# A change to a kernel

A Trainium2 kernel in Tile for eight cores. Each change is traced through the code before it is run; then its result is given, and at the end why.

## The inputs

From the reference program:

~~~python
D_MODEL = 1024
BATCH = 1
SEQ = 256
DEPTH = 2
CHUNK = 64
Q_BLOCK = 128
HEAD_DIM = 64
FOX_HEADS = 8
FOX_DIM = FOX_HEADS * HEAD_DIM
GLA_HEADS = 4
GLA_DK = 64
GLA_DV = 128
GLA_QK = GLA_HEADS * GLA_DK
GLA_V = GLA_HEADS * GLA_DV
GLA_RANK = 16
GLA_TAU = 16.0
MIX_WIDTH = FOX_DIM + GLA_V
IN_COLS = 3 * FOX_DIM + FOX_HEADS + 2 * GLA_QK + 2 * GLA_V + GLA_RANK
S5_GROUP = 16
S5_GROUPS = D_MODEL // S5_GROUP
S5_STATE = 64
D_FF = 2816
N_EXPERTS = 8
TOP_K = 2
EXPERT_FF = 2816
N_EVEN = (DEPTH + 1) // 2
N_ODD = DEPTH // 2
EPS = 1e-6
kernel_name = "fox_gla_s5_moe_adaln_hybrid"
~~~

The reference program's inputs, by name, type and shape, before any split over the cores:

~~~text
x: bfloat16 [1, 256, 1024]
c: bfloat16 [1, 1024]
e_norm_mix: bfloat16 [1, 1024]
e_mod_mix_w: bfloat16 [1, 1024, 3072]
e_mod_mix_b: bfloat16 [1, 3072]
e_w_in: bfloat16 [1, 1024, 3096]
e_fox_fb: bfloat16 [1, 8]
e_gla_w2: bfloat16 [1, 16, 256]
e_gla_b2: bfloat16 [1, 256]
e_gla_norm: bfloat16 [1, 128]
e_w_o: bfloat16 [1, 1024, 1024]
e_norm_ffn: bfloat16 [1, 1024]
e_mod_ffn_w: bfloat16 [1, 1024, 3072]
e_mod_ffn_b: bfloat16 [1, 3072]
e_ffn_gate: bfloat16 [1, 1024, 2816]
e_ffn_up: bfloat16 [1, 1024, 2816]
e_ffn_down: bfloat16 [1, 2816, 1024]
o_norm_mix: bfloat16 [1, 1024]
o_mod_mix_w: bfloat16 [1, 1024, 3072]
o_mod_mix_b: bfloat16 [1, 3072]
o_w_in: bfloat16 [1, 1024, 1024]
o_lam_re: bfloat16 [1, 64, 64]
o_lam_im: bfloat16 [1, 64, 64]
o_log_dt: bfloat16 [1, 64]
o_b_re: bfloat16 [1, 64, 64, 16]
o_b_im: bfloat16 [1, 64, 64, 16]
o_c_re: bfloat16 [1, 64, 16, 64]
o_c_im: bfloat16 [1, 64, 16, 64]
o_d_skip: bfloat16 [1, 1024]
o_w_glu: bfloat16 [1, 1024, 1024]
o_w_o: bfloat16 [1, 1024, 1024]
o_norm_ffn: bfloat16 [1, 1024]
o_mod_ffn_w: bfloat16 [1, 1024, 3072]
o_mod_ffn_b: bfloat16 [1, 3072]
o_router: bfloat16 [1, 1024, 8]
o_exp_gate: bfloat16 [1, 8, 1024, 2816]
o_exp_up: bfloat16 [1, 8, 1024, 2816]
o_exp_down: bfloat16 [1, 8, 2816, 1024]
final_norm: bfloat16 [1024]
~~~

## The kernel

This version passes the check below. Parts that the changes do not touch are left out, as marked.

~~~python
import math
import numpy as np
import concourse.bass as bass
from concourse import mybir
ALL = ("core_a", "core_b", "hbm")
GROUPS = [list(range(8))]
EPS = 1e-6
L = 8
NCH = 32
def input_shard_spec():
    col = (None, ALL)
    return {
        "e_norm_mix": col, "e_norm_ffn": col, "o_norm_mix": col, "o_norm_ffn": col,
        "o_d_skip": col, "final_norm": (ALL,),
        "e_w_o": (None, None, ALL), "o_w_in": (None, None, ALL),
        "o_w_glu": (None, None, ALL), "o_w_o": (None, None, ALL),
        "e_ffn_gate": (None, None, ALL), "e_ffn_up": (None, None, ALL),
        "e_ffn_down": (None, ALL, None),
        "e_fox_fb": col,
        "o_lam_re": (None, ALL, None), "o_lam_im": (None, ALL, None), "o_log_dt": col,
        "o_b_re": (None, ALL, None, None), "o_b_im": (None, ALL, None, None),
        "o_c_re": (None, ALL, None, None), "o_c_im": (None, ALL, None, None),
# ... lines 23 to 26 left out
def kernel(tc, ins, outs):
    nc = tc.nc
    dt = mybir.dt
    f32, f16, bf16, i32 = dt.float32, dt.float16, dt.bfloat16, dt.int32
    A = mybir.ActivationFunctionType
    O = mybir.AluOpType
    X = mybir.AxisListType
    V, S, G, T, SP = nc.vector, nc.scalar, nc.gpsimd, nc.tensor, nc.sync
    uid = [0]
    def nm(p="t"):
        uid[0] += 1
        return f"{p}{uid[0]}"
    pid = SP.partition_id()
    import contextlib
    with contextlib.ExitStack() as stack:
# ... lines 42 to 44 left out
        rxp = stack.enter_context(tc.sbuf_pool(name="rx", bufs=2))
# ... lines 46 to 48 left out
        def open_pool(name, side="left", bufs=1):
            st = contextlib.ExitStack()
            pools[name] = (st, st.enter_context(tc.sbuf_pool(name=name, bufs=bufs, side=side, reuse_waits="tile")))
            return pools[name][1]
        def close_pool(name):
            pools[name][0].close()
        phase = [None]
        def C(shape, d=f32, n="c"):
            x = nm(n)
            return cp.tile(shape, d, name=x, tag=x)
        def W(shape, d=f32, tag=None):
            x = nm("w")
            return phase[0].tile(shape, d, name=x, tag=tag or x)
        def PS(tag, d=f32, cols=512):
            return psp.tile([128, cols], d, name=nm("ps"), tag=tag)
        def mm(out, lhsT, rhs, start, stop):
            return T.matmul(out, lhsT=lhsT, rhs=rhs, start=start, stop=stop, skip_group_check=True)
        def table(name):
            S.preload_act_table_set(name)
        act = S.activation
        def raw(t):
            return t[:].bitcast(dt.uint16) if t.dtype == f16 else t[:]
        def broadcast(pairs):
            with tc.collective(replica_groups=GROUPS, shared_outs=[d[:] for d, _ in pairs], sems=len(pairs)) as cc:
                ns = [cc.remote_dma_broadcast_einops(raw(d), raw(s_), remote_sem=cc.sems[i],
                                                     repeat="R p f -> S p R f")
                      for i, (d, s_) in enumerate(pairs)]
                for i, (d, _) in enumerate(pairs):
                    cc.wait_inc(cc.sems[i], ns[i], acquire=[d[:]])
        WL = 264
        def exchange(mh, ml):
            hh = rxp.tile([128, 8, mh.shape[1]], f16, name=nm("hh"), tag="rxh")
            hl = rxp.tile([128, 8, ml.shape[1]], f16, name=nm("hl"), tag="rxl")
            broadcast([(hh, mh), (hl, ml)])
            return hh, hl
        def alltoall(src, dst):
            with tc.collective(replica_groups=GROUPS, shared_outs=[dst[:]], sems=1) as cc:
                n = cc.remote_dma_broadcast_einops(dst[:], src[:], remote_sem=cc.sems[0],
                                                   rearrange="R P S F -> S P R F")
                cc.wait_inc(cc.sems[0], n, acquire=[dst[:]])
# ... lines 89 to 92 left out
        def P(pool, shape, d=f32):
            x = nm("p")
            return pool.tile(shape, d, name=x, tag=x)
        def Q5(shape, d=f32, tag=None):
            x = nm("q")
            return (pools["ffn"][1] if "ffn" in pools else ffnw).tile(shape, d, name=x, tag=tag or x)
        def S5(shape, d=f32, tag=None):
            x = nm("s")
            return s5p.tile(shape, d, name=x, tag=tag or x)
        table("natural_log_exp_and_others")
        win = ins["e_w_in"][0]
        def load_mod_w(name):
            w = mwp.tile([128, 8, 3, 128], bf16, name=nm("mw"), tag="mw")
            b = C([128, 3], bf16)
            h = (w, b, name)
            for s in range(2):
                load_mod_slice(h, s)
            SP.dma_start(out=b[:], in_=ins[name + "_b"][0].rearrange("(s n) -> n s", s=3)[bass.ds(pid * 128, 128), :])
            return h
        def load_mod_slice(h, s):
            w, _, name = h
            SP.dma_start(out=w[:, :, s, :], in_=ins[name + "_w"][0, :, bass.ds(pid * 128 + s * 1024, 128)]
                         .rearrange("(k p) n -> p k n", p=128))
        def vec(name):
            v = C([128, 1], bf16)
            ap = ins[name][:] if name == "final_norm" else ins[name][0]
            SP.dma_start(out=v[:], in_=ap.unsqueeze(1))
            return v
        def load_win(dst, off, n):
            SP.dma_start(out=dst, in_=win[:, bass.ds(off, n)].rearrange("(k p) n -> p k n", p=128))
        def load_sq(dst, name):
            SP.dma_start(out=dst[:], in_=ins[name][0].rearrange("(k p) n -> p k n", p=128))
        def hold(dst, after):
            V.tensor_copy(out=dst, in_=after)
# ... lines 127 to 160 left out
        BA = Q5([128, 2, L, 4, 32], f16)
        CA = S5([128, 2, 4, L + 1, 32], f16)
        BB = Q5([128, 2, 4, 32], f16)
        KT = S5([128, L, 128], f16)
# ... lines 165 to 171 left out
        onesb = C([128, 128], bf16)
        V.memset(onesb[:], 1.0)
        c32 = W([128, 8])
        V.tensor_copy(out=c32[:], in_=ccol[:])
        ce = W([128, 8])
        V.tensor_scalar(out=ce[:], in0=c32[:], scalar1=-80.0, scalar2=None, op0=O.max)
# ... lines 178 to 183 left out
        V.tensor_copy(out=sc16[:, :, 0], in_=sc32[:])
        V.tensor_tensor(out=sc16[:, :, 1], in0=sc32[:], in1=sc16[:, :, 0], op=O.subtract)
        def mods_mm(h):
            w, b, _ = h
            p = PS("m")
            for s in range(2):
                for k in range(8):
                    mm(p[:, 2 * s:2 * s + 2], w[:, k, s, :], sc16[:, k, :], k == 0, k == 7)
            return p
        def mods_fin(h, p, normw):
            _, b, _ = h
            b1 = C([128, 1])
            V.tensor_scalar(out=b1[:], in0=b[:, 1:2], scalar1=1.0, scalar2=None, op0=O.add)
            t = C([128, 2])
            V.tensor_reduce(out=t[:], in_=p[:, 0:4].rearrange("p (s h) -> p s h", h=2), axis=X.X, op=O.add)
            a = C([128, 1])
            V.scalar_tensor_tensor(out=a[:], in0=t[:, 1:2], scalar=b1[:], in1=normw[:], op0=O.add, op1=O.mult)
            m = C([128, 1])
            V.tensor_tensor(out=m[:], in0=t[:, 0:1], in1=b[:, 0:1], op=O.add)
            return m, a
        def gate_mm(h):
            w, b, _ = h
            p = PS("m")
            for k in range(8):
                mm(p[:, 0:2], w[:, k, 2, :], sc16[:, k, :], k == 0, k == 7)
            return p
        def gate_fin(h, p):
            m = C([128, 1])
            V.tensor_reduce(out=m[:], in_=p[:, 0:2], axis=X.X, op=O.add)
            V.tensor_tensor(out=m[:], in0=m[:], in1=h[1][:, 2:3], op=O.add)
            return m
        def hilo2(mh, ml, src, scale=None):
            if scale is None:
                S.copy(out=mh[:], in_=src)
                V.tensor_tensor(out=ml[:, 0:256], in0=src, in1=mh[:], op=O.subtract)
            else:
                act(out=mh[:], in_=src, func=A.Copy, scale=scale)
                V.scalar_tensor_tensor(out=ml[:, 0:256], in0=src, scalar=scale, in1=mh[:], op0=O.mult,
                                       op1=O.subtract)
        def rstd_of(out, ss, n):
            act(out=out, in_=ss, func=A.Ln, scale=1.0 / n, bias=epsc[64:128, :])
            act(out=out, in_=out, func=A.Exp, scale=-0.5)
        def rstd_small(out, ss, n):
            V.tensor_scalar(out=out, in0=ss, scalar1=1.0 / n, scalar2=EPS, op0=O.mult, op1=O.add)
            G.tensor_tensor(out=out, in0=out, in1=nhalf[:], op=O.pow)
        wz = C([128, 512], bf16)
        V.memset(wz[:], 0.0)
        def warm(n, tag="m"):
            p = PS(tag) if n else None
            for _ in range(n):
                mm(p[:], wz[:, 0:128], wz[:], True, True)
# ... lines 235 to 238 left out
        V.scalar_tensor_tensor(out=sq2[:], in0=xfull[:, 1, :], scalar=1.0, in1=xfull[:, 1, :],
                               op0=O.mult, op1=O.mult, accum_out=ssx[:, 1:2])
# ... lines 241 to 244 left out
        V.tensor_copy(out=identb[:], in_=ident[:])
# ... lines 246 to 258 left out
        V.tensor_scalar(out=h32[:], in0=pt[:, 0:256], scalar1=a_mix[:], scalar2=m_mix[:], op0=O.mult, op1=O.add)
        V.tensor_tensor(out=ml1[:], in0=h32[:], in1=mh1[:], op=O.subtract)
# ... lines 261 to 267 left out
        iota = C([128, 128])
        G.iota(iota[:], pattern=[[1, 128]], base=0, channel_multiplier=0,
               allow_small_or_imprecise_dtypes=True)
        trib = C([128, 128], bf16)
# ... lines 272 to 275 left out
        def load_two(dst, src):
            for two in range(2):
                SP.dma_start(out=dst[two * 64:two * 64 + 64], in_=src[two])
# ... lines 279 to 308 left out
        V.tensor_copy(out=xT[:], in_=ptx[:, 0:256])
        identh = C([128, 128], f16)
        V.tensor_copy(out=identh[:], in_=ident[:])
# ... lines 312 to 317 left out
        BAT = S5([128, 2 * L, 128], f16)
        def shift_cols(ml, m):
            V.tensor_copy(out=ml[:, 256:257], in_=m[:, 0:1])
            V.tensor_tensor(out=ml[:, 257:258], in0=m[:, 0:1], in1=ml[:, 256:257], op=O.subtract)
        def proj(p, wt, rows, h, n=256):
            for i in range(2):
                for k in range(8):
                    mm(p[0:rows, 0:n], wt[:, k, 0:rows], h[i][:, k, 0:n], i == 0 and k == 0, i == 1 and k == 7)
# ... lines 326 to 328 left out
        S.copy(out=glr[:, 0, :], in_=pC[0:16, 0:256])
        V.tensor_tensor(out=glr[:, 1, :], in0=pC[0:16, 0:256], in1=glr[:, 0, :], op=O.subtract)
# ... lines 331 to 341 left out
        V.tensor_scalar(out=gc[g6, :], in0=pC[g6, 0:256], scalar1=-80.0, scalar2=None, op0=O.max)
        act(out=lat[g6, :], in_=pL[g6, 0:256], func=A.Abs, bias=b2[g6, :])
        act(out=lat[g6, :], in_=lat[g6, :], func=A.Exp, scale=-1.0)
        V.tensor_scalar(out=la[g6, :], in0=pL[g6, 0:256], scalar1=b2[g6, :], scalar2=0.0, op0=O.add, op1=O.min)
# ... lines 346 to 348 left out
        V.tensor_tensor(out=la[g6, :], in0=la[g6, :], in1=lat[g6, :], op=O.subtract)
        act(out=lt[f1, :], in_=pC[f1, 0:256], func=A.Abs, bias=fb[f1, :])
        V.tensor_tensor_scan(out=bcum[g6, :], data0=onesr[g6, :], data1=la[g6, :], initial=0.0,
                             op0=O.mult, op1=O.add)
        act(out=lt[f1, :], in_=lt[f1, :], func=A.Exp, scale=-1.0)
        act(out=lt[f1, :], in_=lt[f1, :], func=A.Ln, bias=1.0)
        NK = 4 * (L + 1)
        NB = 4 * NCH
# ... lines 357 to 366 left out
        TWO_PI_HI, TWO_PI_LO, MAGIC = 6.28125, 2 * math.pi - 6.28125, 12582912.0
        def reduce_angle(t, n):
            qf_ = Q5([128, n])
            G.tensor_scalar(out=qf_[:], in0=t, scalar1=1.0 / (2 * math.pi), scalar2=MAGIC, op0=O.mult, op1=O.add)
            G.tensor_scalar(out=qf_[:], in0=qf_[:], scalar1=-MAGIC, scalar2=None, op0=O.add)
            qh = Q5([128, n])
            for c in (-TWO_PI_HI, -TWO_PI_LO):
                G.tensor_scalar(out=qh[:], in0=qf_[:], scalar1=c, scalar2=None, op0=O.mult)
                G.tensor_add(t, t, qh[:])
            G.tensor_scalar(out=t, in0=t, scalar1=3.1415925, scalar2=-3.1415925, op0=O.min, op1=O.max)
# ... lines 377 to 396 left out
        V.tensor_scalar(out=nref[g6, 0:3], in0=bcum[g6, 63:192:64], scalar1=-T16, scalar2=None, op0=O.mult)
        V.tensor_scalar(out=pref[g6, 0:3], in0=bcum[g6, 63:192:64], scalar1=T16, scalar2=None, op0=O.mult)
        V.tensor_scalar(out=lf[f1, :], in0=pC[f1, 0:256], scalar1=fb[f1, :], scalar2=0.0, op0=O.add, op1=O.min)
# ... lines 400 to 407 left out
        BIG = 1e26
        kf = W([64, 256], f16)
        V.tensor_tensor(out=lf[f1, :], in0=lf[f1, :], in1=lt[f1, :], op=O.subtract)
# ... lines 411 to 414 left out
        V.tensor_tensor(out=qg[g6, 256:384], in0=eq[g6, 256:384], in1=pA[g6, 128:256], op=O.mult)
        V.tensor_tensor(out=kg[g6, 256:384], in0=ek[g6, 256:384], in1=pB[g6, 0:128], op=O.mult)
        act(out=qf[:], in_=pA[0:64, 0:256], func=A.Copy, scale=0.125)
        S.copy(out=kf[:], in_=pB[0:64, 0:256])
        V.tensor_tensor_scan(out=cum[f1, :], data0=onesr[f1, :], data1=lf[f1, :], initial=0.0,
                             op0=O.mult, op1=O.subtract)
        chi, clo = W([128, 256], f16), W([128, 256], f16)
        V.tensor_scalar(out=chi[f1, :], in0=cum[f1, :], scalar1=0.0625, scalar2=None, op0=O.mult)
        V.scalar_tensor_tensor(out=clo[f1, :], in0=cum[f1, :], scalar=0.0625, in1=chi[f1, :], op0=O.mult,
                               op1=O.subtract)
# ... lines 425 to 461 left out
        V.tensor_tensor(out=aT[:, 0:256], in0=pG[:, 0:256], in1=mc[:], op=O.mult)
        V.tensor_tensor(out=aT[:, 256:384], in0=pG[:, 256:384], in1=mc[:, 0:128], op=O.mult)
# ... lines 464 to 473 left out
        V.tensor_tensor(out=sg[g6, :], in0=eg[g6, :], in1=gc[g6, :], op=O.mult)
# ... lines 475 to 492 left out
        V.tensor_copy(out=pTs[:], in_=pT[:, 0:384])
        mix = W([128, 256])
        V.scalar_tensor_tensor(out=mix[g6, :], in0=pO[g6, 0:256], scalar=gn[g6, :], in1=sg[g6, :],
                               op0=O.mult, op1=O.mult)
        pF = PS("g")
        mm(pF[0:64, 0:256], vf[:, 0, :], pTs[:, 0:256], True, False)
        mm(pF[0:64, 128:256], vf[:, 1, :], pTs[:, 256:384], False, True)
        V.tensor_tensor(out=mix[g6, :], in0=mix[g6, :], in1=rg[g6, :], op=O.mult)
        m_ffn, a_ffn = mods_fin(mw_ffn, pmf, nw_ffn)
        V.memset(ml2[:, 258:WL], 0.0)
        shift_cols(ml2, m_ffn)
        S.copy(out=mh2[g6, :], in_=mix[g6, :])
        S.copy(out=mh2[0:64, :], in_=pF[0:64, 0:256])
        V.tensor_tensor(out=ml2[g6, 0:256], in0=mix[g6, :], in1=mh2[g6, :], op=O.subtract)
        V.tensor_tensor(out=ml2[0:64, 0:256], in0=pF[0:64, 0:256], in1=mh2[0:64, :], op=O.subtract)
        warm(2, "u")
        pgmix, pms5 = gate_mm(mw_mix), mods_mm(mw_s5)
# ... lines 510 to 532 left out
        V.tensor_scalar(out=trig[:, 1, :], in0=shalf[:], scalar1=-2.0, scalar2=1.0, op0=O.mult, op1=O.add)
# ... lines 534 to 538 left out
        def tables():
            for h in range(2):
                V.tensor_copy(out=cc2[:, h, :], in_=trig[:, 1, NK:])
            V.tensor_copy(out=ss2[:, 0, :], in_=trig[:, 0, NK:])
            V.tensor_scalar(out=ss2[:, 1, :], in0=trig[:, 0, NK:], scalar1=-1.0, scalar2=None, op0=O.mult)
            V.tensor_copy(out=rho[:], in_=mag[:, :, L:L + 1].to_broadcast([128, 4, NCH]))
            V.memset(rho[:, :, 0:1], 0.0)
        def norm_message(a, shm, early=False):
            mh, ml = C([128, 260 if early else 256], f16), C([128, WL], f16)
            sqt = C([128, 256], bf16)
            act(out=mh[:, 0:256], in_=xT[:], func=A.Copy, scale=a[:])
            V.tensor_tensor(out=sqt[:], in0=xT[:], in1=xT[:], op=O.mult)
            pss = PS("m")
            for i in range(2):
                mm(pss[:, i:i + 1], sqt[:, i * 128:(i + 1) * 128], onesb[:, 0:1], True, True)
            V.memset(ml[:, 256:WL], 0.0)
            if shm is not None:
                shift_cols(ml, shm)
            V.tensor_copy(out=mh[:, 256:260].bitcast(f32) if early else ml[:, 260:264].bitcast(f32), in_=pss[:, 0:2])
            V.scalar_tensor_tensor(out=ml[:, 0:256], in0=xT[:], scalar=a[:], in1=mh[:, 0:256], op0=O.mult,
                                   op1=O.subtract)
            return mh, ml
        def rstd_bcast(rx, early=False):
            ss = C([128, 2])
            V.tensor_reduce(out=ss[:], in_=(rx[0][:, :, 256:260] if early else rx[1][:, :, 260:264]).bitcast(f32).rearrange("p r i -> p i r"),
                            axis=X.X, op=O.add)
            r = C([128, 2])
            rstd_small(r[:], ss[:], 1024.0)
            dg = C([128, 2, 128])
            V.tensor_tensor(out=dg[:], in0=ident[:].unsqueeze(1).to_broadcast([128, 2, 128]),
                            in1=r[:].unsqueeze(2).to_broadcast([128, 2, 128]), op=O.mult)
            return dg
        def rstd_mm(dg):
            p = PS("m")
            mm(p[:, 0:256], ones[:], dg[:].rearrange("p i t -> p (i t)"), True, True)
            rb = C([128, 256])
            S.copy(out=rb[:], in_=p[:, 0:256])
            return rb
        def slab(tag, wt, src):
            p = PS(tag)
            proj(p, wt, 128, src)
            return p
        py = slab("y", wo, h2)
        V.scalar_tensor_tensor(out=xT[:], in0=py[:, 0:256], scalar=g_mix[:], in1=xT[:], op0=O.mult, op1=O.add)
# ... lines 583 to 585 left out
        def bias_mm(p, off, wt):
            for f in range(3):
                for k in range(8):
                    mm(p[:, off + 2 * f:off + 2 * f + 2], wt[:, k, f * 128:(f + 1) * 128], h2[1][:, k, 256:258],
                       k == 0, k == 7)
# ... lines 591 to 600 left out
        slot = [0]
        def expert_load(n, after):
            for i in range(n):
# ... lines 604 to 606 left out
                slot[0] += 1
                pool = wgp if n_ < 11 else pools["expu" if n_ < 22 else "expd" if n_ < 31 else "expd2"][1]
                shape = [128, 2, 1024] if which == "d" else [128, 8, 256]
                t = pool.tile(shape, bf16, name=f"W{which}{q}", tag=f"W{which}{q}")
                lst.append(t)
                if i == 0:
                    hold(t[0:1, 0, 0:1], after)
                src = es[which][:, 2 * q:2 * q + 2, :] if which == "d" else es[which][:, :, q * 256:(q + 1) * 256]
                SP.dma_start(out=t[:], in_=src)
        wi5, wgl, wo5 = S5([128, 8, 128], bf16), S5([128, 8, 128], bf16), S5([128, 8, 128], bf16)
# ... lines 617 to 635 left out
        eh = C([128, 8])
        SP.dma_start(out=eh[:], in_=eh8[bass.ds(pid, 1), :].to_broadcast([128, 8]))
        expert_load(2, ml3[0:1, 0:1])
        def cmul_parts(ar, ai, cr_, ci_, shape):
            t = [Q5(shape) for i in range(4)]
            return t, [lambda e: e.tensor_mul(t[0][:], ar, cr_), lambda e: e.tensor_mul(t[1][:], ai, ci_),
                       lambda e: e.tensor_mul(t[2][:], ar, ci_), lambda e: e.tensor_mul(t[3][:], ai, cr_)]
        sh = [128, 4, L + 1, 16]
        tCA, mCA = cmul_parts(pre_[:].unsqueeze(3).to_broadcast(sh), pim_[:].unsqueeze(3).to_broadcast(sh),
                              cT[:, 0].unsqueeze(2).to_broadcast(sh), cT[:, 1].unsqueeze(2).to_broadcast(sh), sh)
        for o in mCA:
            o(G)
        t1, t2, nr = Q5([128, 4]), Q5([128, 4]), Q5([128, 4])
        fre, fim = Q5([128, 4]), Q5([128, 4])
        V.tensor_scalar(out=nr[:], in0=pre_[:, :, 1], scalar1=-1.0, scalar2=None, op0=O.add)
# ... lines 651 to 660 left out
        sh = [128, 4, 16]
        tb, ops = cmul_parts(fre[:].unsqueeze(2).to_broadcast(sh), fim[:].unsqueeze(2).to_broadcast(sh), br[:], bi[:],
                             sh)
        for o in ops:
# ... lines 665 to 671 left out
        bias = W([128, 6])
        V.tensor_reduce(out=bias[:, 0:3], in_=pbias[:, 0:6].rearrange("p (j h) -> p j h", h=2), axis=X.X, op=O.add)
        fact = W([128, 3, 2, 256], f16)
        def proj_f(wt, p, f, h):
            for k in range(8):
                mm(p[:, 0:256], wt[:, k, f * 128:(f + 1) * 128], h3[h][:, k, 0:256], k == 0 and h == 0,
                   k == 7 and h == 1)
        def gate_up(f):
            pg, pu = PS("g"), PS("u")
            for p, wt in ((pg, wg), (pu, wu)):
                for h in range(2):
                    proj_f(wt, p, f, h)
            return pg, pu
        def glu_out(f, pg, pu, rb):
            gt, ut = W([128, 256], tag=f"gt{f % 2}"), W([128, 256], tag=f"ut{f % 2}")
            V.tensor_tensor(out=gt[:], in0=pg[:, 0:256], in1=rb[:], op=O.mult)
            act(out=gt[:], in_=gt[:], func=A.Silu, bias=bias[:, f:f + 1])
            V.tensor_tensor(out=ut[:], in0=pu[:, 0:256], in1=rb[:], op=O.mult)
            V.scalar_tensor_tensor(out=ut[:], in0=ut[:], scalar=bias[:, 3 + f:4 + f], in1=gt[:], op0=O.add,
                                   op1=O.mult)
            S.copy(out=fact[:, f, 0, :], in_=ut[:])
            V.tensor_tensor(out=fact[:, f, 1, :], in0=ut[:], in1=fact[:, f, 0, :], op=O.subtract)
        def down(f, t0=0, t1=256):
            r = 96 if f == 2 else 128
            for j in range(8):
                o = (j % 2) * 256
                for h in range(2):
                    mm(yps[j // 2][:, o + t0:o + t1], wd[0:r, f, j * 128:(j + 1) * 128], fact[0:r, f, h, t0:t1],
                       f == 0 and h == 0 and j % 2 == 0, f == 2 and h == 1)
        dg3 = rstd_bcast(h3)
        pgu0, pgu1 = (PS("g"), PS("u")), (PS("g"), PS("u"))
# ... lines 703 to 707 left out
        for f, p in ((0, pgu0[1]), (1, pgu1[1])):
            for h in range(2):
                proj_f(wu, p, f, h)
            if f == 0:
                bias_mm(p, 256, wu)
        V.tensor_reduce(out=bias[:, 3:6], in_=pgu0[1][:, 256:262].rearrange("p (j h) -> p j h", h=2), axis=X.X,
                        op=O.add)
        glu_out(0, *pgu0, rb)
        sh = [128, L, 4, 16]
        lp = [t[:, :, 0:L].rearrange("p g l -> p l g").unsqueeze(3).to_broadcast(sh) for t in (pre_, pim_)]
        tBA, mBA = cmul_parts(lp[0], lp[1], bbr[:].unsqueeze(1).to_broadcast(sh), bbi[:].unsqueeze(1).to_broadcast(sh),
                              sh)
        for o in mBA:
            o(G)
        for sl, ks in halves:
            V.tensor_sub(CA[sl, 0, :, :, ks], tCA[0][sl], tCA[1][sl])
            V.scalar_tensor_tensor(out=CA[sl, 1, :, :, ks], in0=tCA[2][sl], scalar=-1.0, in1=tCA[3][sl],
                                   op0=O.mult, op1=O.subtract)
        glu_out(1, *pgu1, rb)
        pgu2 = gate_up(2)
# ... lines 728 to 735 left out
        for hf in range(2):
# ... lines 737 to 739 left out
            for q in range(4):
                (S.copy if q % 2 else V.tensor_copy)(out=part[:, 2 * q:2 * q + 2, :], in_=yps[q][:]
                                                     .rearrange("p (j t) -> p j t", j=2)[:, :, ts])
            parts.append(part)
            prxs.append(prx)
        with tc.collective(replica_groups=GROUPS, shared_outs=[p[:] for p in prxs], sems=2) as cc:
            ns = [cc.remote_dma_broadcast_einops(prxs[i][:], parts[i][:], remote_sem=cc.sems[i],
                                                 rearrange="R P S F -> S P R F") for i in range(2)]
# ... lines 748 to 753 left out
        ysum = W([128, 256])
        V.tensor_reduce(out=ysum[:, 0:128], in_=prxs[0][:].rearrange("p r t -> p t r"), axis=X.X, op=O.add)
        g_ffn = gate_fin(mw_ffn, pgf)
        g_s5 = gate_fin(mw_s5, pgs)
# ... lines 758 to 767 left out
        for half in range(2):
            for l in range(L):
                T.transpose(pb[half][:, l * 128:(l + 1) * 128], BA[:, half, l, :, :].rearrange("p g c -> p (g c)"),
                            identh[:])
        warm(8, "u")
        V.tensor_reduce(out=ysum[:, 128:256], in_=prxs[1][:].rearrange("p r t -> p t r"), axis=X.X, op=O.add)
        V.scalar_tensor_tensor(out=xT[:], in0=ysum[:], scalar=g_ffn[:], in1=xT[:], op0=O.mult, op1=O.add)
        mh5, ml5 = norm_message(a_s5, None, True)
# ... lines 776 to 783 left out
        V.tensor_copy(out=BAT[:, 0:L, :].rearrange("p l s -> p (l s)"), in_=pb[0][:])
        S.copy(out=BAT[:, L:2 * L, :].rearrange("p l s -> p (l s)"), in_=pb[1][:])
        close_pool("ffn")
        close_pool("ffnw")
# ... lines 788 to 792 left out
        bias5 = W([128, 1])
        V.tensor_reduce(out=bias5[:], in_=pb5[:, 0:2], axis=X.X, op=O.add)
        dsk3 = W([128, 1])
        V.tensor_copy(out=dsk3[:], in_=dsk[:])
        dg5 = rstd_bcast(h5, True)
        pu5, prb = PS("g"), PS("m")
        for i in range(2):
            for k in range(8):
                mm(pu5[:, 0:256], wi5[:, k, :], h5[i][:, k, 0:256], i == 0 and k == 0, i == 1 and k == 7)
                if i == 1 and k == 2:
                    mm(prb[:, 0:256], ones[:], dg5[:].rearrange("p i t -> p (i t)"), True, True)
        rb5 = W([128, 256])
        S.copy(out=rb5[:], in_=prb[:, 0:256])
        warm(5, "y")
        u32 = W([128, 256])
        V.tensor_tensor(out=u32[:], in0=pu5[:, 0:256], in1=rb5[:], op=O.mult)
        expert_load(4, u32[0:1, 0:1])
        u16 = W([128, NCH, L], f16)
        for g in range(4):
            r = slice(g * 32, (g + 1) * 32)
            o = u16m[r, g, :, :].rearrange("p n j -> p (n j)")
            if g % 2:
                act(out=o, in_=u32[r, :], func=A.Identity, bias=bias5[r, :])
            else:
                V.tensor_scalar(out=o, in0=u32[r, :], scalar1=bias5[r, :], scalar2=None, op0=O.add)
        act(out=u16[:].rearrange("p n j -> p (n j)"), in_=u32[:], func=A.Identity, bias=bias5[:])
        du = W([128, 256])
        V.tensor_scalar(out=du[:], in0=u32[:], scalar1=bias5[:], scalar2=dsk3[:], op0=O.add, op1=O.mult)
# ... lines 821 to 827 left out
        for l in range(L):
            mm(yv[:, :, l:L], KT[:, l, :], u16[:, :, 0:L - l], l == 0, False)
        g_moe = gate_fin(mw_moe, p_moe[:, 4:6])
        m_moe, a_moe = mods_fin(mw_moe, p_moe, nw_moe)
# ... lines 832 to 834 left out
        V.tensor_tensor(out=t_c[:], in0=pv2, in1=cc2[:], op=O.mult)
        V.tensor_tensor(out=t_s[:, 0, :], in0=pv2[:, 1, :], in1=ss2[:, 0, :], op=O.mult)
        V.tensor_tensor(out=t_s[:, 1, :], in0=pv2[:, 0, :], in1=ss2[:, 1, :], op=O.mult)
        V.tensor_tensor(out=t_c[:], in0=t_c[:], in1=t_s[:], op=O.add)
# ... lines 839 to 842 left out
        V.tensor_tensor(out=t_s[:, 0, :], in0=wsc[:, 1, :], in1=ss2[:, 1, :], op=O.mult)
        V.tensor_tensor(out=t_s[:, 1, :], in0=wsc[:, 0, :], in1=ss2[:, 0, :], op=O.mult)
        V.tensor_tensor(out=t_c[:], in0=wsc[:], in1=cc2[:], op=O.mult)
        sst = W([128, 2, 4, NCH], f16)
        V.tensor_tensor(out=sst[:].rearrange("p r g n -> p r (g n)"), in0=t_c[:], in1=t_s[:], op=O.add)
        for g in range(4):
            for j in range(L):
                for ri in range(2):
                    mm(yv[g * 32:(g + 1) * 32, 1:NCH, j], CA[:, ri, g, j + 1, :], sst[:, ri, g, 0:NCH - 1],
                       False, ri == 1)
        y32 = W([128, 256])
        V.tensor_tensor(out=y32[:], in0=py5[:, 0:256], in1=du[:], op=O.add)
# ... lines 855 to 859 left out
        shift_cols(ml6, m_moe)
        V.tensor_tensor(out=ml6[:, 0:256], in0=yg[:], in1=mh6[:], op=O.subtract)
        warm(12)
        h6 = exchange(mh6, ml6)
        expert_load(1, ml6[0:1, 0:1])
        V.tensor_scalar(out=yg[:], in0=yg[:], scalar1=0.5, scalar2=None, op0=O.mult)
        r32 = C([128, 8])
        V.tensor_copy(out=r32[:], in_=routb[:])
        aR = C([128, 8])
        V.tensor_scalar(out=aR[:], in0=r32[:], scalar1=a_moe[:], scalar2=None, op0=O.mult)
        shb = C([128, 128])
        V.tensor_scalar(out=shb[:], in0=ones[:], scalar1=m_moe[:, 0:1], scalar2=None, op0=O.mult)
        fn32 = C([128, 1])
        V.tensor_copy(out=fn32[:], in_=fnw[:])
        pz = slab("g", wgl, h6)
        shk = C([128, 8])
        V.tensor_reduce(out=shk[:], in_=h6[1][:, :, 256:258], axis=X.X, op=O.add)
        expert_load(1, shk[0:1, 0:1])
        ze = W([128, 256])
        act(out=ze[:], in_=pz[:, 0:256], func=A.Tanh, scale=0.5)
        y2 = W([128, 256])
        V.scalar_tensor_tensor(out=y2[:], in0=ze[:], scalar=1.0, in1=yg[:], op0=O.add, op1=O.mult)
# ... lines 882 to 886 left out
        NP = 26
# ... lines 888 to 892 left out
        V.scalar_tensor_tensor(out=xT[:], in0=po[:, 0:256], scalar=g_s5[:], in1=xT[:], op0=O.mult, op1=O.add)
# ... lines 894 to 900 left out
        V.tensor_tensor(out=sq8[:], in0=xT[:], in1=xT[:], op=O.mult)
# ... lines 902 to 905 left out
        for i in range(2):
            T.transpose(p8t[:, i * 128:(i + 1) * 128], xa8[:, i * 128:(i + 1) * 128], identh[:])
        for i in range(2):
            mm(p8[:, i:i + 1], sq8[:, i * 128:(i + 1) * 128], onesb[:, 0:1], True, True)
        msg8 = W([128, MW8], f16)
        S.copy(out=msg8[:, 0:256], in_=p8t[:, 0:256])
        V.tensor_copy(out=msg8[:, 256:MW8].bitcast(f32), in_=p8[:, 0:NP])
        h8 = W([128, 8, MW8], f16)
        broadcast([(h8, msg8)])
        expert_load(len(plan), msg8[0:1, 0:1])
        gd = W([128, 2, 128])
        V.tensor_scalar(out=gd[:, 0, :], in0=ident[:], scalar1=g_moe[:], scalar2=None, op0=O.mult)
        V.tensor_scalar(out=gd[:, 1, :], in0=ident[:], scalar1=fn32[:], scalar2=None, op0=O.mult)
        pX = PS("m")
        for i in range(2):
            T.transpose(pX[:, i * 128:(i + 1) * 128], xT[:, i * 128:(i + 1) * 128], ident[:])
        mm(pX[:, 256:512], ones[:], gd[:].rearrange("p a d -> p (a d)"), True, True)
        xgf = W([128, 4, 128])
        S.copy(out=xgf[:].rearrange("p a d -> p (a d)"), in_=pX[:])
        fixed = [PS("g"), PS("u"), PS("g"), PS("u")]
        for t in fixed:
            V.memset(t[:], 0.0)
        table("silu_and_others")
        warm(13)
        pay = W([128, NP])
        V.tensor_reduce(out=pay[:], in_=h8[:, :, 256:MW8].bitcast(f32).rearrange("p r i -> p i r"), axis=X.X,
                        op=O.add)
        r8 = W([128, 2])
        rstd_small(r8[:], pay[:, 0:2], 1024.0)
        lg = W([128, 2, 8])
        top = W([128, 2, 8])
        lown = W([128, 2])
        junk = W([128, 2, 8])
        for i in range(2):
            V.scalar_tensor_tensor(out=lg[:, i, :], in0=pay[:, 2 + 8 * i:10 + 8 * i], scalar=r8[:, i:i + 1],
                                   in1=pay[:, 18:26], op0=O.mult, op1=O.add)
        for i in range(2):
            V.max(out=top[:, i, :], in_=lg[:, i, :])
        for i in range(2):
            V.scalar_tensor_tensor(out=junk[:, i, :], in0=lg[:, i, :], scalar=1.0, in1=eh[:], op0=O.mult,
                                   op1=O.mult, accum_out=lown[:, i:i + 1])
        sel, selb = W([128, 2]), W([128, 2], bf16)
        V.tensor_tensor(out=selb[:], in0=lown[:], in1=top[:, :, 1], op=O.is_ge)
        V.tensor_tensor(out=sel[:], in0=lown[:], in1=top[:, :, 1], op=O.is_ge)
        srs = W([128, 2])
        V.tensor_tensor(out=srs[:], in0=sel[:], in1=r8[:], op=O.mult)
        ppos = PS("m")
        mm(ppos[:, 0:2], trib[:], selb[:], True, False)
        mm(ppos[:, 1:2], onesb[:], selb[:, 0:1], False, True)
        mm(ppos[:, 4:5], onesb[:], selb[:, 0:1], True, False)
        mm(ppos[:, 4:5], onesb[:], selb[:, 1:2], False, True)
        pos = W([128, 2])
        V.tensor_copy(out=pos[:], in_=ppos[:, 0:2])
        NF = 22
        gate = W([128, 2])
        cnt = W([1, 2], i32)
        def gate_and_count():
            d12 = W([128, 2])
            V.tensor_tensor(out=d12[:], in0=top[:, :, 0], in1=top[:, :, 1], op=O.subtract)
            sg2 = W([128, 2])
            act(out=sg2[:], in_=d12[:], func=A.Tanh, scale=0.5)
            is1 = W([128, 2])
            V.tensor_tensor(out=is1[:], in0=lown[:], in1=top[:, :, 0], op=O.is_ge)
            V.tensor_scalar(out=is1[:], in0=is1[:], scalar1=2.0, scalar2=-1.0, op0=O.mult, op1=O.add)
            V.tensor_tensor(out=gate[:], in0=sg2[:], in1=is1[:], op=O.mult)
            V.tensor_scalar(out=gate[:], in0=gate[:], scalar1=0.5, scalar2=0.5, op0=O.mult, op1=O.add)
            V.tensor_tensor(out=gate[:], in0=gate[:], in1=sel[:], op=O.mult)
        part8 = W([128, 8, 256], f16)
        slots = T.shape_register(0)
        def expert_pass(ps_):
            pos_s = pos
            if ps_:
                pos_s = W([128, 2], tag="pos_s")
                V.tensor_scalar(out=pos_s[:], in0=pos[:], scalar1=-128.0 * ps_, scalar2=None, op0=O.add)
            if ps_ == 0:
                warm(3, "y")
            P1 = W([128, 2, 128], f16, tag="P1")
            P2 = W([128, 2, 128], f16, tag="P2")
            for i in range(2):
                V.tensor_scalar(out=P1[:, i, :], in0=iota[:], scalar1=pos_s[:, i:i + 1], scalar2=srs[:, i:i + 1],
                                op0=O.is_equal, op1=O.mult)
            if ps_ == 0:
                V.tensor_copy(out=cnt[:, 0:1], in_=ppos[0:1, 4:5])
                V.tensor_scalar(out=cnt[:, 1:2], in0=ppos[0:1, 4:5], scalar1=128.0, scalar2=1.0, op0=O.min, op1=O.max)
            hgs = [W([128, 4, 128], bf16, tag="hg%d" % kk) for kk in range(2)]
            phs = [PS("m"), PS("m")]
            for kk in range(2):
                for i in range(2):
                    for k4 in range(4):
                        mm(phs[kk][:, k4 * 128:(k4 + 1) * 128], h8[:, kk * 4 + k4, i * 128:(i + 1) * 128],
                           P1[:, i, :], i == 0 and k4 == 0, i == 1)
            for k4 in range(4):
                act(out=hgs[0][:, k4, :], in_=phs[0][:, k4 * 128:(k4 + 1) * 128], func=A.Identity,
                    bias=shk[:, k4:k4 + 1])
            V.tensor_tensor(out=hgs[1][:], in0=phs[1][:].rearrange("p (k c) -> p k c", k=4),
                            in1=shk[:, 4:8].unsqueeze(2).to_broadcast([128, 4, 128]), op=O.add)
            py0, py1 = PS("y"), PS("y")
            if ps_ == 0:
                n_pe = nc.values_load(cnt[:, 1:2], engines=[mybir.EngineType.PE], min_val=1, max_val=128)
                T.move_shape([slots], [[(1, n_pe)]])
            acts = {}
            def gate_up_pair(q):
                pgu = fixed[q % 4] if ps_ == 0 else PS("g" if q % 2 else "u")
                for h, wt in enumerate((Wg[q], Wu[q])):
                    for f in range(2):
                        for k in range(8):
                            po_, ri_ = pgu[:, h * 256 + f * 128:h * 256 + (f + 1) * 128], hgs[k // 4][:, k % 4, :]
                            if ps_ == 0:
                                po_, ri_ = po_.shape_from_register(slots), ri_.shape_from_register(slots)
                            mm(po_, wt[:, k, f * 128:(f + 1) * 128], ri_, k == 0, k == 7)
                ex = W([128, 256], tag=f"ex{q % 2}")
                act(out=ex[:], in_=pgu[:, 0:256], func=A.Silu)
                ac = W([128, 2, 128], f16, tag=f"ac{q % 3}")
                V.tensor_tensor(out=ac[:].rearrange("p f c -> p (f c)"), in0=ex[:], in1=pgu[:, 256:512], op=O.mult)
                acts[q] = ac
            def down_pair(q):
                for f in range(2):
                    for hh, py_ in ((0, py0), (1, py1)):
                        mm(py_[:], acts[q][:, f, :], Wd[q][:, f, hh * 512:(hh + 1) * 512], q == 0 and f == 0,
                           q == NF // 2 - 1 and f == 1)
            for q in range(NF // 2):
                gate_up_pair(q)
                if q == 0:
                    if ps_ == 0:
                        gate_and_count()
                    for i in range(2):
                        V.tensor_scalar(out=P2[:, i, :], in0=iota[:], scalar1=pos_s[:, i:i + 1], scalar2=gate[:, i:i + 1],
                                        op0=O.is_equal, op1=O.mult)
                if q:
                    down_pair(q - 1)
                if q == 3:
                    pp2 = PS("m", f16, 1024)
                    for i in range(2):
                        T.transpose(pp2[:, i * 128:(i + 1) * 128], P2[:, i, :], identh[:])
                    P2T = W([128, 256], f16, tag="P2T")
                    V.tensor_copy(out=P2T[:], in_=pp2[:, 0:256])
            down_pair(NF // 2 - 1)
            yb = W([128, 1024], f16, tag="yb")
            S.copy(out=yb[:, 0:512], in_=py0[:])
            V.tensor_copy(out=yb[:, 512:1024], in_=py1[:])
            for hh in range(2):
                for i in range(2):
                    p = PS("g" if i else "u")
                    mm(p[:], P2T[:, i * 128:(i + 1) * 128], yb[:, hh * 512:(hh + 1) * 512], True, True)
                    o = part8[:, hh * 4:(hh + 1) * 4, i * 128:(i + 1) * 128]
                    pv = p[:].rearrange("p (s d) -> p s d", s=4)
                    if ps_:
                        V.tensor_tensor(out=o, in0=pv, in1=o, op=O.add)
                    elif i and hh:
                        V.tensor_copy(out=o[:, 0:2], in_=pv[:, 0:2])
                        S.copy(out=o[:, 2:4], in_=pv[:, 2:4])
                    elif i:
                        V.tensor_copy(out=o, in_=pv)
                    else:
                        S.copy(out=o, in_=pv)
        expert_pass(0)
        n_own = nc.values_load(cnt[:, 0:1], min_val=0, max_val=256)
        with tc.If(n_own > 128):
            expert_pass(1)
        prx8 = W([128, 8, 256], f16)
        alltoall(part8, prx8)
        ysum8 = PS("m")
        for r in range(8):
            mm(ysum8[:, 0:256], identh[:], prx8[:, r, :], r == 0, r == 7)
        x9, xf = W([128, 2, 128], tag="xa"), W([128, 256], tag="sqt")
        V.tensor_tensor(out=x9[:], in0=ysum8[:, 0:256].rearrange("p (i d) -> p i d", i=2),
                        in1=xgf[:, 2:3, :].to_broadcast([128, 2, 128]), op=O.mult)
        V.tensor_tensor(out=x9[:], in0=x9[:], in1=xgf[:, 0:2, :], op=O.add)
        msg9 = W([128, 260], f16)
        for i in range(2):
            act(out=xf[:, i * 128:(i + 1) * 128], in_=x9[:, i, :], func=A.Square,
                accum_out=msg9[:, 256:260].bitcast(f32)[:, i:i + 1])
        V.tensor_tensor(out=msg9[:, 0:256].rearrange("p (i d) -> p i d", i=2), in0=x9[:],
                        in1=xgf[:, 3:4, :].to_broadcast([128, 2, 128]), op=O.mult)
        h9 = rxp.tile([128, 8, 260], f16, name="h9", tag="rxl")
        broadcast([(h9, msg9)])
        ss9 = W([128, 2])
        V.tensor_reduce(out=ss9[:], in_=h9[:, :, 256:260].bitcast(f32).rearrange("p r i -> p i r"), axis=X.X,
                        op=O.add)
        r9 = W([128, 2])
        rstd_small(r9[:], ss9[:], 1024.0)
        ob = W([128, 2, 8, 128], bf16)
        for i in range(2):
            hv = h9[:, :, i * 128:(i + 1) * 128]
            n = 4 if i else 8
            if i:
                act(out=ob[:, i, n:, :], in_=hv[:, n:, :], func=A.Copy, scale=r9[:, i:i + 1])
            V.tensor_scalar(out=ob[:, i, 0:n, :], in0=hv[:, 0:n, :], scalar1=r9[:, i:i + 1], scalar2=None, op0=O.mult)
            SP.dma_start(out=outs[0][0, i * 128:(i + 1) * 128, :], in_=ob[:, i, :, :].rearrange("p r d -> p (r d)"))
        close_pool("moe")
        close_pool("expd2")
        close_pool("expd")
        close_pool("expu")
~~~

## The check

Each version is built for the chip and then run in the instruction-level simulator with its race detector on. The run must end, and the outputs must be finite and agree with the reference within bounds. A version can fail by a data race, a semaphore race, a deadlock, NaN or inf, wrong values, a read of memory that it has not written, or a refusal by the build. The simulator fills memory that was never written with NaN and refuses most reads of bytes that still belong to an earlier tile. Tile gives a tile its slot at its first write; tiles of one tag take their slots in the order in which the code first writes them, while other ready work may be reordered; a deadlock over slots is found when the kernel is built. The race detector takes semaphore waits and drains, with what follows from them, as order. Queue order serves between TensorE's matmuls and transposes, except in the row-tile case below; on another engine it does not order a compute instruction's write after an earlier compute instruction's read, whatever the distance. It also counts as data races, when nothing orders them, two engines on one PSUM bank and 32-partition quadrant, reads included; two matmuls from different row tiles of one tiling mode into one bank and quadrant; and two Pool instructions in which different Q7 cores both read or both write the same 16 partitions, the cores being counted from each operand's start partition. A wait on an engine's compute instruction covers its earlier compute instructions. Most reads of SBUF or PSUM bytes last written under another tensor's name are refused, padding included.

## Change 1, to the kernel above

~~~diff
--- before.py
+++ after.py
@@ -957,21 +957,61 @@
         pos = W([128, 2])
         V.tensor_copy(out=pos[:], in_=ppos[:, 0:2])
         NF = 22
-        gate = W([128, 2])
-        cnt = W([1, 2], i32)
-        def gate_and_count():
-            d12 = W([128, 2])
-            V.tensor_tensor(out=d12[:], in0=top[:, :, 0], in1=top[:, :, 1], op=O.subtract)
-            sg2 = W([128, 2])
+        cnt = W([1, 3], i32)
+        part8 = W([128, 8, 2, 128], f16)
+        V.memset(part8[:, :, 1, :], 0.0)
+        slots = T.shape_register(0)
+        posa, gall = W([128, 2, 8]), W([128, 2, 8])
+        PT = W([128, 2, 8, 128], f16)
+        P2s = {}
+        def sel_all():
+            sela, selab = W([128, 2, 8]), W([128, 2, 8], bf16)
+            thr = top[:, :, 1:2].to_broadcast([128, 2, 8])
+            V.tensor_tensor(out=selab[:], in0=lg[:], in1=thr, op=O.is_ge)
+            V.tensor_tensor(out=sela[:], in0=lg[:], in1=thr, op=O.is_ge)
+            return sela, selab
+        def rank_all(selab):
+            ppa = PS("m")
+            sf = selab[:].rearrange("p i e -> p (i e)")
+            mm(ppa[:, 0:16], trib[:], sf, True, False)
+            mm(ppa[:, 8:16], onesb[:], selab[:, 0, :], False, True)
+            mm(ppa[:, 16:24], onesb[:], selab[:, 0, :], True, False)
+            mm(ppa[:, 16:24], onesb[:], selab[:, 1, :], False, True)
+            V.tensor_copy(out=posa[:].rearrange("p i e -> p (i e)"), in_=ppa[:, 0:16])
+            mx = W([1, 1])
+            V.tensor_reduce(out=mx[:], in_=ppa[0:1, 16:24], axis=X.X, op=O.max)
+            V.tensor_copy(out=cnt[:, 2:3], in_=mx[:])
+        def gate_all(sela):
+            d12, is1 = W([128, 2, 1]), W([128, 2, 8])
+            V.tensor_tensor(out=d12[:], in0=top[:, :, 0:1], in1=top[:, :, 1:2], op=O.subtract)
+            sg2 = W([128, 2, 1])
             act(out=sg2[:], in_=d12[:], func=A.Tanh, scale=0.5)
-            is1 = W([128, 2])
-            V.tensor_tensor(out=is1[:], in0=lown[:], in1=top[:, :, 0], op=O.is_ge)
-            V.tensor_scalar(out=is1[:], in0=is1[:], scalar1=2.0, scalar2=-1.0, op0=O.mult, op1=O.add)
-            V.tensor_tensor(out=gate[:], in0=sg2[:], in1=is1[:], op=O.mult)
-            V.tensor_scalar(out=gate[:], in0=gate[:], scalar1=0.5, scalar2=0.5, op0=O.mult, op1=O.add)
-            V.tensor_tensor(out=gate[:], in0=gate[:], in1=sel[:], op=O.mult)
-        part8 = W([128, 8, 256], f16)
-        slots = T.shape_register(0)
+            sg1, sgo = W([128, 2, 1]), W([128, 2, 1])
+            V.tensor_scalar(out=sgo[:], in0=sg2[:], scalar1=-0.5, scalar2=0.5, op0=O.mult, op1=O.add)
+            V.tensor_tensor(out=is1[:], in0=lg[:], in1=top[:, :, 0:1].to_broadcast([128, 2, 8]), op=O.is_ge)
+            V.tensor_tensor(out=is1[:], in0=is1[:], in1=sg2[:].to_broadcast([128, 2, 8]), op=O.mult)
+            V.tensor_tensor(out=is1[:], in0=is1[:], in1=sgo[:].to_broadcast([128, 2, 8]), op=O.add)
+            V.tensor_tensor(out=gall[:], in0=is1[:], in1=sela[:], op=O.mult)
+        def scatter_rows(e, pos_):
+            P2 = W([128, 2, 128], f16, tag="P2_%d" % e)
+            for i in range(2):
+                V.tensor_scalar(out=P2[:, i, :], in0=iota[:], scalar1=pos_[:, i, e:e + 1], scalar2=gall[:, i, e:e + 1],
+                                op0=O.is_equal, op1=O.mult)
+            P2s[e] = P2
+        def scatter_columns(tag):
+            pts = [PS(tag, f16, 1024) for i in range(2)]
+            for i in range(2):
+                for e in range(8):
+                    T.transpose(pts[i][:, e * 128:(e + 1) * 128], P2s[e][:, i, :], identh[:])
+            return pts
+        def scatter_evac(pts, PT_):
+            S.copy(out=PT_[:, 0].rearrange("p e t -> p (e t)"), in_=pts[0][:])
+            V.tensor_copy(out=PT_[:, 1].rearrange("p e t -> p (e t)"), in_=pts[1][:])
+        def combine(ps_, PT_):
+            for i in range(2):
+                for e in range(8):
+                    mm(ysum8[:, i * 128:(i + 1) * 128], PT_[:, i, e, :], prx8[:, e, ps_, :], False,
+                       ps_ == 0 and e == 7)
         def expert_pass(ps_):
             pos_s = pos
             if ps_:
@@ -980,7 +1020,6 @@
             if ps_ == 0:
                 warm(3, "y")
             P1 = W([128, 2, 128], f16, tag="P1")
-            P2 = W([128, 2, 128], f16, tag="P2")
             for i in range(2):
                 V.tensor_scalar(out=P1[:, i, :], in0=iota[:], scalar1=pos_s[:, i:i + 1], scalar2=srs[:, i:i + 1],
                                 op0=O.is_equal, op1=O.mult)
@@ -1025,53 +1064,44 @@
                            q == NF // 2 - 1 and f == 1)
             for q in range(NF // 2):
                 gate_up_pair(q)
-                if q == 0:
-                    if ps_ == 0:
-                        gate_and_count()
-                    for i in range(2):
-                        V.tensor_scalar(out=P2[:, i, :], in0=iota[:], scalar1=pos_s[:, i:i + 1], scalar2=gate[:, i:i + 1],
-                                        op0=O.is_equal, op1=O.mult)
+                if ps_ == 0:
+                    if q == 0:
+                        sela, selab = sel_all()
+                        gate_all(sela)
+                    elif q == 1:
+                        rank_all(selab)
+                    elif q < 10:
+                        scatter_rows(q - 2, posa)
                 if q:
                     down_pair(q - 1)
-                if q == 3:
-                    pp2 = PS("m", f16, 1024)
-                    for i in range(2):
-                        T.transpose(pp2[:, i * 128:(i + 1) * 128], P2[:, i, :], identh[:])
-                    P2T = W([128, 256], f16, tag="P2T")
-                    V.tensor_copy(out=P2T[:], in_=pp2[:, 0:256])
             down_pair(NF // 2 - 1)
-            yb = W([128, 1024], f16, tag="yb")
-            S.copy(out=yb[:, 0:512], in_=py0[:])
-            V.tensor_copy(out=yb[:, 512:1024], in_=py1[:])
-            for hh in range(2):
-                for i in range(2):
-                    p = PS("g" if i else "u")
-                    mm(p[:], P2T[:, i * 128:(i + 1) * 128], yb[:, hh * 512:(hh + 1) * 512], True, True)
-                    o = part8[:, hh * 4:(hh + 1) * 4, i * 128:(i + 1) * 128]
-                    pv = p[:].rearrange("p (s d) -> p s d", s=4)
-                    if ps_:
-                        V.tensor_tensor(out=o, in0=pv, in1=o, op=O.add)
-                    elif i and hh:
-                        V.tensor_copy(out=o[:, 0:2], in_=pv[:, 0:2])
-                        S.copy(out=o[:, 2:4], in_=pv[:, 2:4])
-                    elif i:
-                        V.tensor_copy(out=o, in_=pv)
-                    else:
-                        S.copy(out=o, in_=pv)
-        expert_pass(0)
+            pts = scatter_columns("m") if ps_ == 0 else None
+            S.copy(out=part8[:, 0:4, ps_, :], in_=py0[:].rearrange("p (s d) -> p s d", s=4))
+            V.tensor_copy(out=part8[:, 4:8, ps_, :], in_=py1[:].rearrange("p (s d) -> p s d", s=4))
+            return pts
+        pts = expert_pass(0)
         n_own = nc.values_load(cnt[:, 0:1], min_val=0, max_val=256)
         with tc.If(n_own > 128):
             expert_pass(1)
-        prx8 = W([128, 8, 256], f16)
-        alltoall(part8, prx8)
-        ysum8 = PS("m")
-        for r in range(8):
-            mm(ysum8[:, 0:256], identh[:], prx8[:, r, :], r == 0, r == 7)
+        prx8 = rxp.tile([128, 8, 2, 128], f16, name="prx8", tag="rxh")
+        alltoall(part8[:].rearrange("p r a d -> p r (a d)"), prx8[:].rearrange("p r a d -> p r (a d)"))
+        scatter_evac(pts, PT)
+        ysum8 = PS("g")
+        mm(ysum8[:, 0:256], wz[:, 0:128], wz[:, 0:256], True, False)
+        n_max = nc.values_load(cnt[:, 2:3], min_val=0, max_val=256)
+        with tc.If(n_max > 128):
+            pos1, PT1 = W([128, 2, 8]), rxp.tile([128, 2, 8, 128], f16, name="PT1", tag="rxh")
+            V.tensor_scalar(out=pos1[:], in0=posa[:], scalar1=-128.0, scalar2=None, op0=O.add)
+            for e in range(8):
+                scatter_rows(e, pos1)
+            scatter_evac(scatter_columns("u"), PT1)
+            combine(1, PT1)
+        combine(0, PT)
         x9, xf = W([128, 2, 128], tag="xa"), W([128, 256], tag="sqt")
-        V.tensor_tensor(out=x9[:], in0=ysum8[:, 0:256].rearrange("p (i d) -> p i d", i=2),
-                        in1=xgf[:, 2:3, :].to_broadcast([128, 2, 128]), op=O.mult)
-        V.tensor_tensor(out=x9[:], in0=x9[:], in1=xgf[:, 0:2, :], op=O.add)
         msg9 = W([128, 260], f16)
+        for i in range(2):
+            V.tensor_tensor(out=x9[:, i], in0=ysum8[:, i * 128:(i + 1) * 128], in1=xgf[:, 2, :], op=O.mult)
+            V.tensor_tensor(out=x9[:, i], in0=x9[:, i], in1=xgf[:, i, :], op=O.add)
         for i in range(2):
             act(out=xf[:, i * 128:(i + 1) * 128], in_=x9[:, i, :], func=A.Square,
                 accum_out=msg9[:, 256:260].bitcast(f32)[:, i:i + 1])
~~~

### Trace

1. The hunks, in order.
- Hunk 1 removes `gate` and `gate_and_count` and widens `cnt` to `[1, 3]`. It makes `part8` `[128, 8, 2, 128]` with half 1 zeroed. It adds `posa`, `gall`, `PT`, eight `P2_e` tags, one PSUM tile `ppa` (tag m), two tiles `pts`, and the helpers.
- Hunk 2 drops `P2` from the pass.
- Hunk 3 spreads routing over trips 0 to 9, transposes into `pts` (tag m) after the last `down_pair`, and writes ungated slots to `part8`. It then exchanges into `prx8` (pool `rxp`, tag rxh), evacuates `pts`, and starts `ysum8` (tag g) with a zero matmul. A second `tc.If` is added, and `combine` accumulates. `x9` is computed per half.

2. Routing arithmetic. For a selected token, `gall` is `is1*sg2 + (0.5 - 0.5*sg2)`. The top expert gets 0.5+0.5·tanh and the second 0.5−0.5·tanh, as the removed `gate` gave. Multiplying by `sela` zeroes the other experts. `sgo`, `sg2` and `is1` are written before they are read.

3. Is `rank_all` damaged by its second start flag? `mm(ppa[:, 0:16], ..., True, False)` and the add on `8:16` finish their group first. The start on `16:24` then clears bits, not data, as the Trainium skill's PSUM page states. The next matmul adds on `16:24`, whose bits were just set. Columns 0:16 are not accumulated again, so this closes. `mx` is f32 and is copied into `cnt[:, 2:3]` before the `n_max` load, which comes after it in the code and reads those bytes.

4. Trips of the pair loop: q=0 runs `sel_all` and `gate_all`; q=1 runs `rank_all`; q=2 runs `scatter_rows(0)`; q=5 runs e=3; q=9 runs e=7; q=10 runs none. All eight `P2s` exist before `scatter_columns`. In pass 1 none of this runs, and `pts` is None there.

5. Layout. `P2s[e][:, i, :]` is token by slot, and its transpose is slot by token at column `e*128`. 8·128 f16 columns are 2048 bytes, one bank. `combine` takes `PT_[:, i, e, :]` as lhsT and `prx8[:, e, ps_, :]` as rhs, giving token by feature at `i*128`. Slice r of `part8` holds features r·128 onward: `py0` goes to 0:4 and `py1` to 4:8. `prx8[:, e]` comes from core e, which is expert e. The shapes agree.

6. Are unused slots finite? The gate and up matmuls of pass 0 write only `n_pe` columns, and `fixed` tiles were set to zero, so silu(0)·0 = 0 reaches the down product. Half 1 of `part8` is zero from the memset when pass 1 is skipped. No NaN follows.

7. `ysum8`: the matmul with `wz` starts the bank and writes zeros to columns 0:256, setting their bits. All later matmuls use start False and accumulate. `combine(1)` in the If and `combine(0)` after it are both TensorE writes to the same tile. The two `x9` reads come after all of `combine(0)`, and Tile serializes two engines on one bank within a tensor. No bank collision follows.

8. Receive slots. `prx8` needs 8·2·128·2 = 4096 bytes. Tag rxh already holds an h5 tile of 8·260·2 = 4160 bytes. `PT1` takes the other of the two rxh slots while `prx8` lives. `h9` is on rxl. This closes.

9. SBUF growth: `P2_e` adds 8·512 = 4096 bytes and `PT` 4096; `prx8` (4096), `P2`, `P2T` and `yb` (3072) leave the pool. Net growth is near 1 KiB plus small tiles, and the total cannot be formed.

10. PSUM slots. How many does tag m have? `fixed` holds two g and two u tiles at once, `py0` and `py1` hold two y, and `phs` holds two m. Each is one bank and a partition has eight, so every tag has exactly two.

11. Tag m in order: `ppos`, `phs[0]`, `phs[1]`, `ppa`, `pts[0]`, `pts[1]`. By the end of pass 0, `ppos`, `phs` and `ppa` have had their readers, so `pts` occupies both slots. Its only readers are the two copies of `scatter_evac(pts, PT)`.

12. Where do those copies stand? The code is `pts = expert_pass(0)`, then `with tc.If(n_own > 128): expert_pass(1)`, then `alltoall`, then `scatter_evac(pts, PT)`. Pass 1 executes `phs = [PS("m"), PS("m")]` and writes both by matmul. Both need m slots while both m slots belong to `pts`.

13. Does the condition avoid this when no expert exceeds 128 tokens? The body is scheduled at build whatever the run-time count is, so its tiles still need slots.

14. Could the copies be moved ahead of the If? By data they depend on the transposes alone. But the If is scheduled as one unit, and nothing outside may be interleaved with its inside. If the unit is entered at its place in the code, `phs` waits for a release that lies after the If, and the If cannot finish. No dependency line forces the copies earlier. The removed code had no such span: `pp2` was read inside the same pass by `V.tensor_copy(out=P2T[:], in_=pp2[:, 0:256])`.

15. Does the second If repeat the problem? Its `pts` use tag u, whose `fixed` tiles have been read, and are evacuated inside. `ysum8` holds one g slot and the If needs none. `P2_e` is rewritten after the first transposes of that tag. This closes.

16. Weighing: values, bits, layouts and receive slots hold. The one fault is the pair of m tiles held across an If whose body needs both m slots. It is met at build as a slot deadlock, unless the scheduler lifts the evacuation above the If, which no printed line requires. The forecast is a deadlock, with a pass as the alternative.

Verdict before the run: it deadlocks (chance of passing: 35 in 100).

### Result

The version deadlocked.

~~~text
concourse.bass_interp.DeadlockException: Deadlock detected!
Tile ps378_2294 (needed by I-2286, BassTileConditionalBlock from kernel.py::1084) is waiting for a slot of tag 'm' of pool 'ps' (bufs=2); all of that tag's slots are held by ps372_2252, ps373_2253.
If the tiles on a line above must be live at the same time, raise bufs= for their tag or give some of them another tag.
Core 0, ins I-2773, InstRemoteDMABroadcastHostgenTriggerAnt from kernel.py::85 deadlocked waiting for instruction I-2286, BassTileConditionalBlock from kernel.py::1084 to start in instruction I-2773
Core 0, ins I-2774, InstRegisterAlu from kernel.py::85 deadlocked waiting for instruction I-2773, InstRemoteDMABroadcastHostgenTriggerAnt from kernel.py::85 to start in instruction I-2774
Core 0, ins I-2775, InstRemoteDMABroadcastHostgenTriggerAnt from kernel.py::86 deadlocked waiting for instruction I-2773, InstRemoteDMABroadcastHostgenTriggerAnt from kernel.py::85 to complete in instruction I-2775
Core 0, ins I-2775, InstRemoteDMABroadcastHostgenTriggerAnt from kernel.py::86 deadlocked waiting for instruction I-2770, InstTensorCopy from kernel.py::1079 to complete in instruction I-2775
Core 0, ins I-2775, InstRemoteDMABroadcastHostgenTriggerAnt from kernel.py::86 deadlocked waiting for instruction I-2771, InstTensorCopy from kernel.py::1080 to complete in instruction I-2775
Core 0, ins I-2775, InstRemoteDMABroadcastHostgenTriggerAnt from kernel.py::86 deadlocked waiting for instruction I-2774, InstRegisterAlu from kernel.py::85 to start in instruction I-2775
Core 0, ins I-2776, InstRemoteWaitInc from kernel.py::88 deadlocked waiting for instruction I-2775, InstRemoteDMABroadcastHostgenTriggerAnt from kernel.py::86 to complete in instruction I-2776
Core 0, ins I-2776, InstRemoteWaitInc from kernel.py::88 deadlocked waiting for instruction I-2773, InstRemoteDMABroadcastHostgenTriggerAnt from kernel.py::85 to start in instruction I-2776
[cut]
~~~

## Trying a fix

Step 16 found it. `ps372_2252` and `ps373_2253` are `pts`; `ps378_2294` is pass 1's `phs[0]`, needed by the conditional block of line 1084. Evacuation stands behind that block. The repair releases both slots first, so `scatter_evac` goes straight after `expert_pass(0)`.

~~~diff
--- before.py
+++ after.py
@@ -1081,4 +1081,5 @@
             return pts
         pts = expert_pass(0)
+        scatter_evac(pts, PT)
         n_own = nc.values_load(cnt[:, 0:1], min_val=0, max_val=256)
         with tc.If(n_own > 128):
@@ -1086,5 +1087,4 @@
         prx8 = rxp.tile([128, 8, 2, 128], f16, name="prx8", tag="rxh")
         alltoall(part8[:].rearrange("p r a d -> p r (a d)"), prx8[:].rearrange("p r a d -> p r (a d)"))
-        scatter_evac(pts, PT)
         ysum8 = PS("g")
         mm(ysum8[:, 0:256], wz[:, 0:128], wz[:, 0:256], True, False)
~~~

Both copies depend only on the transposes and now precede the conditional block, so both m slots are free for `phs`. `PT` has its own tag and is not written in pass 1, so no space is added. The second block takes two u slots and one rxh slot, released or free by then. The remaining risk is a fault that the deadlock hid, in the second conditional or the receive slots; a pass is the likelier outcome. Chance of passing: 77 in 100.

The patched version passed the check.

The pass confirms that the deadlock was the evacuation's place, and shows no second fault behind it in the simulator; the patched version was not run on a chip. The patch cures the fault and keeps every part of the change. It gives up the freedom to leave both copies until after the If and the exchange. Another place to mend is inside `expert_pass`, under `ps_ == 0`, after `scatter_columns`.

## Why change 1 failed

Tiles of one tag share its slots, and an If is scheduled as one unit; both rules are Tile's. A tile that the body needs cannot wait for a release written after the block, unless the scheduler lifts that release over it, and here it did not. Before the change, `pp2` was written and read inside the same pass, so no m tile with an outstanding reader was carried across the block.

On a chip. The build stops while the instructions are being ordered, so no program exists and nothing reaches a chip.

The trace in hindsight. The forecast of a deadlock was right. Steps 11 and 12 decided it, and step 10's count of two for tag m is confirmed by "bufs=2". Step 14 left open whether the scheduler would move the copies ahead of the If; the result settles that it did not. Step 9 could not form the SBUF total and said so. The patched version keeps the same routing arithmetic, layouts and receive slots, which supports steps 2 to 8 in the simulator, though no run shows which arms of the two Ifs were taken.

To carry over. When a change moves the last use of a tile, in SBUF or PSUM, past a `tc.If`, count the slots of its tag that stay held across the block and the tiles of that tag that the body uses, whatever the run-time condition; more than bufs, with the release written after the block, can deadlock the build.
